# A change to a kernel

A Trainium2 kernel in Tile. Each change is traced through the code before it is run; then its result is given, and at the end why.

## The inputs

From the reference program:

~~~python
D_MODEL = 1024
BATCH = 1
SEQ = 256
DEPTH = 2
N_MIXERS = 2
HEAD_DIM = 64
N_HEADS = D_MODEL // HEAD_DIM
ATTN_WIDTH = N_HEADS * HEAD_DIM
ROPE_THETA = 10000.0
NORM_EPS = 1e-6
NSA_KV_HEADS = 2
NSA_GROUP = N_HEADS // NSA_KV_HEADS
NSA_KV_WIDTH = NSA_KV_HEADS * HEAD_DIM
NSA_BRANCHES = 3
CMP_LEN = 32
CMP_STRIDE = 16
CMP_HIDDEN = 256
SLC_LEN = 64
SLC_TOP = 16
WIN_LEN = 512
NSA_IN = ATTN_WIDTH + 6 * NSA_KV_WIDTH + ATTN_WIDTH + NSA_BRANCHES * N_HEADS
SLC_Q_BLOCK = 32
WIN_Q_BLOCK = 128
DIL_PATTERNS = ((128, 1), (512, 4), (2048, 16))
DIL_GROUP_HEADS = (N_HEADS - 2 * (N_HEADS // 3), N_HEADS // 3, N_HEADS // 3)
DIL_IN = 4 * ATTN_WIDTH
DIL_Q_BLOCK = 32
kernel_name = "hybrid_nsa_dilated_adaln_trunk"
_drawn_inputs = setup_inputs
def setup_inputs(seed: int = 0) -> dict:
    key = jax.random.key(seed)
    ks = jax.random.split(key, 16)
    n_a = len(range(0, DEPTH, N_MIXERS))
    n_b = len(range(1, DEPTH, N_MIXERS))
    D = D_MODEL
    def nrm(k, shape, s):
        return jax.random.normal(k, shape, jnp.float32) * s
    return {
        "x": nrm(ks[0], (BATCH, SEQ, D), 1.0),
        "c": nrm(ks[1], (BATCH, D), 1.0),
        "norm_g": 1.0 + nrm(ks[2], (DEPTH, D), 0.05),
        "ada_w": nrm(ks[3], (DEPTH, D, 3 * D), 0.5 * D ** -0.5),
        "ada_b": nrm(ks[4], (DEPTH, 3 * D), 0.02),
        "nsa_w_in": nrm(ks[5], (n_a, D, NSA_IN), D ** -0.5),
        "nsa_pe_k": nrm(ks[6], (n_a, CMP_LEN, HEAD_DIM), 0.1),
        "nsa_pe_v": nrm(ks[7], (n_a, CMP_LEN, HEAD_DIM), 0.1),
        "nsa_ck_w1": nrm(ks[8], (n_a, CMP_LEN * HEAD_DIM, CMP_HIDDEN), (CMP_LEN * HEAD_DIM) ** -0.5),
        "nsa_ck_w2": nrm(ks[9], (n_a, CMP_HIDDEN, HEAD_DIM), CMP_HIDDEN ** -0.5),
        "nsa_cv_w1": nrm(ks[10], (n_a, CMP_LEN * HEAD_DIM, CMP_HIDDEN), (CMP_LEN * HEAD_DIM) ** -0.5),
        "nsa_cv_w2": nrm(ks[11], (n_a, CMP_HIDDEN, HEAD_DIM), CMP_HIDDEN ** -0.5),
        "nsa_w_out": nrm(ks[12], (n_a, ATTN_WIDTH, D), ATTN_WIDTH ** -0.5),
        "dil_w_in": nrm(ks[13], (n_b, D, DIL_IN), D ** -0.5),
        "dil_w_out": nrm(ks[14], (n_b, ATTN_WIDTH, D), ATTN_WIDTH ** -0.5),
        "final_g": 1.0 + nrm(ks[15], (D,), 0.05),
    }
def setup_inputs(seed=0):
    import zlib
    import numpy as np
    out = dict(_drawn_inputs(seed))
    spreads = {}
    factors = {'norm_g': 5.12,
     'ada_b': 4.402,
     'nsa_pe_k': 8.0,
     'nsa_pe_v': 8.0,
     'nsa_ck_w1': 4.085,
     'nsa_ck_w2': 4.026}
    for name, (base, spread) in spreads.items():
        noise = np.random.default_rng([zlib.crc32(name.encode()), seed]).standard_normal(out[name].shape)
        drawn = base * np.exp(spread * noise) if base else spread * noise
        out[name] = jnp.asarray(drawn.astype(out[name].dtype))
    for name, factor in factors.items():
        out[name] = (out[name] * factor).astype(out[name].dtype)
    return out
~~~

## The kernel

This version passes the check below.

~~~python
import math
from contextlib import ExitStack
import concourse.bass as bass
import concourse.tile as tile
from concourse import mybir
from concourse._compat import with_exitstack
F32 = mybir.dt.float32
F32R = mybir.dt.float32r
AF = mybir.ActivationFunctionType
ALU = mybir.AluOpType
AX = mybir.AxisListType
T, D, NH, DH = 256, 1024, 16, 64
EPS = 1e-6
NEG = -1e30
CO = {}
_off = 0
for _n, _w in (("ident", 128), ("rope", 256), ("causal", 256), ("g0", 256), ("g1", 256), ("g2", 256),
               ("cmask", 32), ("bd", 8), ("sel", 32), ("ginv", 3), ("gsel", 512)):
    CO[_n] = (_off, _off + _w)
    _off += _w
CW = _off
GRP = (0, 6, 11, 16)
def const_table():
    import numpy as np
    t = np.zeros((128, CW), np.float32)
    def put(n, a):
        t[:, CO[n][0]:CO[n][1]] = a.reshape(128, -1)
    put("ident", np.eye(128, dtype=np.float32))
    half = DH // 2
    inv = np.float32(10000.0) ** (-np.arange(half, dtype=np.float32) / np.float32(half))
    ang = np.arange(T, dtype=np.float32)[:, None] * inv[None, :]
    co, si = np.cos(ang), np.sin(ang)
    tab = np.concatenate([co, co, -si, si], axis=1).reshape(2, 128, 128)
    put("rope", np.ascontiguousarray(tab.transpose(1, 0, 2)))
    q = np.arange(128)[:, None] + 128
    s = np.arange(256)[None, :]
    d = q - s
    neg = np.float32(NEG)
    zero = np.float32(0)
    put("causal", np.where(d >= 0, zero, neg))
    put("g0", np.where((d >= 0) & (d <= 128), zero, neg))
    put("g1", np.where((d >= 0) & (d % 4 == 0), zero, neg))
    put("g2", np.where((d >= 0) & (d % 16 == 0), zero, neg))
    tt = (np.arange(128)[:, None, None] + 128 * np.arange(2)[None, :, None])
    n = np.arange(16)[None, None, :]
    put("cmask", np.where((16 * n + 31 <= tt) & (n < 15), zero, neg))
    p = np.arange(128)[:, None]
    put("bd", (p // 16 == np.arange(8)[None, :]).astype(np.float32))
    put("sel", (p % 32 == np.arange(32)[None, :]).astype(np.float32))
    put("ginv", np.broadcast_to(np.array([1 / 6, 1 / 5, 1 / 5], np.float32), (128, 3)))
    gs = np.zeros((128, 4, 128), np.float32)
    for j, (a, b) in enumerate(((0, 0), (1, 1), (1, 2), (2, 2))):
        gs[a, j, :64] = 1
        gs[b, j, 64:] = 1
    put("gsel", gs)
    return t
@with_exitstack
def trunk_kernel(ctx: ExitStack, tc: tile.TileContext, x, c, norm_g, ada_w, ada_b, w_in, pe_k, pe_v,
                 ck1, ck2, cv1, cv2, w_out, dw_in, dw_out, final_g, consts, out):
    nc = tc.nc
    PS = bass.MemoryType.PSUM
    one = ctx.enter_context(tc.tile_pool(name="one", bufs=1))
    wk = ctx.enter_context(tc.tile_pool(name="wk", bufs=2))
    pp = ctx.enter_context(tc.tile_pool(name="pp", bufs=1, space=PS))
    ctx.enter_context(tc.manual_schedule(engines={mybir.EngineType.SP}))
    V, S, G, PE = nc.vector, nc.scalar, nc.gpsimd, nc.tensor
    uid = [0]
    BUFS = {"a4": 11, "hl4": 3, "w2": 7, "pt": 4, "raw": 5, "wh": 4, "wl": 4, "w1": 4, "sm": 8}
    def sb(shape, tag, dt=F32):
        uid[0] += 1
        return wk.tile(shape, dt, name=f"{tag}_{uid[0]}", tag=tag, bufs=BUFS[tag])
    def cst(shape, name, dt=F32):
        return one.tile(shape, dt, name=name)
    PB = {"lin": 3, "s": 2, "t": 2, "o": 1}
    def ps(tag, shape=(128, 512), dt=F32):
        uid[0] += 1
        return pp.tile(list(shape), dt, name=f"ps{tag}_{uid[0]}", tag=tag, bufs=PB[tag])
    def f32(ap):
        return ap.bitcast(F32)
    def split(raw, dve_share=0.25):
        h, l = sb(list(raw.shape), "wh", F32R), sb(list(raw.shape), "wl", F32R)
        S.activation(h, raw, AF.Copy)
        n = raw.shape[-1]
        a = int(round(n * dve_share / 16)) * 16
        if a:
            V.tensor_tensor(l[..., :a], raw[..., :a], f32(h[..., :a]), op=ALU.subtract)
        if a < n:
            G.tensor_tensor(l[..., a:], raw[..., a:], f32(h[..., a:]), op=ALU.subtract)
        return h, l
    vec = cst([72, 128], "vec")
    nc.sync.dma_start(vec[0:8, :], c.rearrange("o (k p) -> (o k) p", p=128))
    ct = cst([128, CW], "ct")
    nc.sync.dma_start(ct[:, 0:128], consts[:, 0:128])
    ident = ct[:, 0:128]
    nc.scalar.dma_start(vec[8:24, :], norm_g.rearrange("l (k p) -> (l k) p", p=128))
    nc.scalar.dma_start(vec[24:72, :], ada_b.rearrange("l (k p) -> (l k) p", p=128))
    xs = [cst([128, D], f"x{i}") for i in range(2)]
    for i in range(2):
        nc.sync.dma_start(xs[i], x[128 * i:128 * (i + 1), :])
    def cc(n, a=0, b=None):
        lo, hi = CO[n]
        return ct[:, lo + a:(hi if b is None else lo + b)]
    ones = cst([128, 128], "ones")
    V.memset(ones, 1.0)
    mhalf = cst([128, 1], "mhalf")
    V.memset(mhalf, -0.5)
    identr = cst([128, 128], "identr", F32R)
    V.tensor_copy(identr, ident)
    adav = ada_w.rearrange("l (k p) (s n) -> l p k s n", p=128, s=3)
    front = {}
    def load_front(k):
        rows = slice(128 * k, 128 * (k + 1))
        a = []
        for b in range(2):
            t_ = sb([128, 4, 2, 128], "a4")
            for s in range(2):
                nc.sync.dma_start(t_[:, :, s, :], adav[0, :, 4 * b:4 * b + 4, s, 128 * k:128 * (k + 1)])
            a.append(t_)
        r1 = sb([128, 944], "raw")
        nc.sync.dma_start(r1[:, 0:640], w_in[rows, 0:640])
        nc.sync.dma_start(r1[:, 640:688], w_in[rows, 2816:2864])
        nc.sync.dma_start(r1[:, 688:944], w_in[rows, 1024:1280])
        r2 = sb([128, 512], "raw")
        nc.sync.dma_start(r2, w_in[rows, 1280:1792])
        front[k] = a, r1, r2
    pv = ps("t")
    PE.transpose(pv[:, 0:72], vec, ident[0:72, 0:72])
    vT = cst([128, 72], "vT")
    V.tensor_copy(vT, pv[:, 0:72])
    cs = cst([128, 8], "cs")
    ce = cst([128, 8], "ce")
    S.activation(ce, vT[:, 0:8], AF.Exp, scale=-1.0)
    V.tensor_scalar(ce, ce, 1.0, None, op0=ALU.add)
    V.reciprocal(ce, ce)
    V.tensor_tensor(cs, ce, vT[:, 0:8], op=ALU.mult)
    b1 = cst([128, 2, 8], "b1")
    for l in range(2):
        V.tensor_scalar(b1[:, l, :], vT[:, 24 + 24 * l + 8:24 + 24 * l + 16], 1.0, None, op0=ALU.add)
    def bshift(l, k):
        return vT[:, 24 + 24 * l + k:24 + 24 * l + k + 1]
    def gcol(l, k):
        return vT[:, 8 + 8 * l + k:8 + 8 * l + k + 1]
    Acol = cst([128, 2, 8], "Acol")
    Bcol = cst([128, 2, 8], "Bcol")
    def normed(xt):
        t_ = sb([128, D], "a4")
        ss = sb([128, 4], "sm")
        S.activation(t_, xt, AF.Square, accum_out=ss[:, 0:1])
        G.tensor_scalar(ss[:, 1:2], ss[:, 0:1], 1.0 / D, EPS, op0=ALU.mult, op1=ALU.add)
        G.tensor_tensor(ss[:, 2:3], ss[:, 1:2], mhalf, op=ALU.pow)
        return t_, ss[:, 2:3]
    hHt = cst([128, 8, T], "hH", F32R)
    hLt = cst([128, 8, T], "hL", F32R)
    xnT = [sb([128, 4, T], "a4") for _ in range(2)]
    xn = []
    for i in range(2):
        t_, r = normed(xs[i])
        V.tensor_scalar(t_, xs[i], r, None, op0=ALU.mult)
        xn.append(t_)
    for kk in range(4):
        p = ps("t")
        for j in range(2):
            for i in range(2):
                PE.transpose(p[:, j * 256 + i * 128:j * 256 + (i + 1) * 128],
                             xn[i][:, (2 * kk + j) * 128:(2 * kk + j + 1) * 128], ident)
        S.activation(xnT[kk // 2][:, 2 * (kk % 2):2 * (kk % 2) + 2, :], p.rearrange("p (a b) -> p a b", a=2), AF.Copy)
    acc = {}
    for i in range(2):
        acc["A", i] = ps("lin")
    acc["B", 0] = ps("lin")
    acc["B", 1] = ps("o")
    for i in range(2):
        acc["C", i] = ps("s")
    for k in range(8):
        load_front(k)
    for k in range(8):
        a, r1, r2 = front[k]
        g = sb([128, 2, 128], "w1")
        V.tensor_scalar(g, a[0][:, 0], cs[:, 0:1], None, op0=ALU.mult)
        for r in range(1, 8):
            V.scalar_tensor_tensor(g, a[r // 4][:, r % 4], cs[:, r:r + 1], g, op0=ALU.mult, op1=ALU.add)
        pc = ps("t")
        for s in range(2):
            PE.matmul(pc[:, s:s + 1], g[:, s, :], ones[:, 0:1], start=True, stop=True)
        V.tensor_scalar(Bcol[:, 0, k:k + 1], pc[:, 0:1], bshift(0, k), None, op0=ALU.add)
        V.tensor_scalar(Acol[:, 0, k:k + 1], pc[:, 1:2], b1[:, 0, k:k + 1], gcol(0, k), op0=ALU.add, op1=ALU.mult)
        hf = sb([128, T], "w1")
        V.tensor_scalar(hf, xnT[k // 4][:, k % 4, :], Acol[:, 0, k:k + 1], Bcol[:, 0, k:k + 1],
                        op0=ALU.mult, op1=ALU.add)
        S.activation(hHt[:, k, :], hf, AF.Copy)
        V.tensor_tensor(hLt[:, k, :], hf, f32(hHt[:, k, :]), op=ALU.subtract)
        w1h, w1l = split(r1, 0.0)
        w2h, w2l = split(r2, 0.0)
        for n, wh, wl, lo, hi in (("A", w1h, w1l, 0, 512), ("B", w1h, w1l, 512, 944), ("C", w2h, w2l, 0, 512)):
            for i in range(2):
                tk = slice(128 * i, 128 * (i + 1))
                o = acc[n, i][:, 0:hi - lo]
                PE.matmul(o, hHt[:, k, tk], wh[:, lo:hi], start=(k == 0), stop=False)
                PE.matmul(o, hLt[:, k, tk], wh[:, lo:hi], start=False, stop=False)
                PE.matmul(o, hHt[:, k, tk], wl[:, lo:hi], start=False, stop=(k == 7))
    nc.sync.dma_start(ct[:, 128:CW], consts[:, 128:CW])
    def load_chunk(w, lo, hi):
        ts = []
        for b in range(4):
            r = sb([128, 2, hi - lo], "raw")
            nc.sync.dma_start(r, w[256 * b:256 * (b + 1), lo:hi].rearrange("(k p) n -> p k n", p=128))
            ts.append(r)
        return ts
    def lin_tok(ts, n, share=0.25):
        hs = [split(r, share) for r in ts]
        for i in range(2):
            o = ps("lin")[:, 0:n]
            tk = slice(128 * i, 128 * (i + 1))
            for k in range(8):
                h, l = hs[k // 2]
                kk = k % 2
                PE.matmul(o, hHt[:, k, tk], h[:, kk, :], start=(k == 0), stop=False)
                PE.matmul(o, hLt[:, k, tk], h[:, kk, :], start=False, stop=False)
                PE.matmul(o, hHt[:, k, tk], l[:, kk, :], start=False, stop=(k == 7))
            yield o
    def split_chunk(ts, share=0.25):
        return [split(r, share) for r in ts]
    def lin_feat(hs, b):
        o = ps("lin")[:, 0:T]
        cb = slice(128 * b, 128 * (b + 1))
        for k in range(8):
            h, l = hs[k // 2]
            kk = k % 2
            PE.matmul(o, h[:, kk, cb], hHt[:, k, :], start=(k == 0), stop=False)
            PE.matmul(o, h[:, kk, cb], hLt[:, k, :], start=False, stop=False)
            PE.matmul(o, l[:, kk, cb], hHt[:, k, :], start=False, stop=(k == 7))
        return o
    def rope(src, i, n):
        lo = CO["rope"][0] + 128 * i
        cosb = ct[:, lo:lo + 64][:, None, :].to_broadcast([128, n, 64])
        s0 = ct[:, lo + 64:lo + 96][:, None, :].to_broadcast([128, n, 32])
        s1 = ct[:, lo + 96:lo + 128][:, None, :].to_broadcast([128, n, 32])
        t1 = sb([128, n, 64], "w2")
        t2 = sb([128, n, 64], "w2")
        V.tensor_tensor(t1, src, cosb, op=ALU.mult)
        V.tensor_tensor(t2[:, :, 0:32], src[:, :, 32:64], s0, op=ALU.mult)
        V.tensor_tensor(t2[:, :, 32:64], src[:, :, 0:32], s1, op=ALU.mult)
        G.tensor_tensor(t1, t1, t2, op=ALU.add)
        return t1
    def q_stack(src, i, n, dst):
        qf = rope(src, i, n)
        hl = sb([128, n, 128], "hl4", F32R)
        S.activation(hl[:, :, 0:64], qf, AF.Copy)
        G.tensor_tensor(hl[:, :, 64:128], qf, f32(hl[:, :, 0:64]), op=ALU.subtract)
        for a, m, d in dst:
            p = ps("t", dt=F32R).rearrange("p (a b) -> p a b", a=4)
            for j in range(m):
                PE.transpose(p[:, j, :], hl[:, a + j, :], identr)
            V.tensor_copy(d[:, :, 128 * i:128 * (i + 1)], f32(p[:, 0:m, :]))
    def k_stack(src, i, n, dst):
        kf = rope(src, i, n)
        kb = kf[:, :, None, :].to_broadcast([128, n, 2, 64])
        kh = sb([128, n, 2, 64], "hl4", F32R)
        kl = sb([128, n, 2, 64], "hl4", F32R)
        S.activation(kh, kb, AF.Copy)
        G.tensor_tensor(kl, kb, f32(kh), op=ALU.subtract)
        for a, dH, dL in dst:
            for srct, d, eng in ((kh, dH, 0), (kl, dL, 1)):
                p = ps("t", dt=F32R).rearrange("p (a b) -> p a b", a=4)
                for j in range(4):
                    PE.transpose(p[:, j, :], srct[:, a + j].rearrange("p a b -> p (a b)"), identr)
                d = d[:, :, 128 * i:128 * (i + 1)]
                if eng:
                    S.activation(d, f32(p), AF.Copy)
                else:
                    V.tensor_copy(d, f32(p))
    gHt = cst([128, 8, T], "gH", F32R)
    gLt = cst([128, 8, T], "gL", F32R)
    qst = [sb([128, 4, T], "a4", F32R) for _ in range(4)]
    kHH = sb([128, 2, 2, T], "a4", F32R)
    kLL = sb([128, 2, 2, T], "a4", F32R)
    qpT = [sb([128, 4, T], "a4") for _ in range(2)]
    v0 = cst([128, 2, 2, 2, 64], "v0")
    ge = cst([128, 2, NH, 3], "ge")
    AK = [cst([128, 2, 288], f"ak{j}") for j in range(2)]
    for j in range(2):
        G.memset(AK[j][:, :, 255:288], 0.0)
    cd = [sb([128, 4, 2, 64], "w2") for i in range(2)]
    def q_plain(src, i, n, pr):
        qp = sb([128, n, 64], "w2")
        S.activation(qp, src, AF.Copy)
        a = 0
        while a < n // 2:
            pa = pr + a
            m = min(n // 2 - a, 4 - pa % 4)
            p = ps("t").rearrange("p (a b) -> p a b", a=4)
            for j in range(m):
                PE.transpose(p[:, j, :], qp[:, 2 * (a + j):2 * (a + j) + 2, :].rearrange("p a b -> p (a b)"), ident)
            S.activation(qpT[pa // 4][:, pa % 4:pa % 4 + m, 128 * i:128 * (i + 1)], p[:, 0:m, :], AF.Copy)
            a += m
    for i in range(2):
        B = acc["B", i]
        q2 = B[:, 0:128].rearrange("p (h d) -> p h d", d=64)
        S.activation(ge[:, i].rearrange("p a b -> p (a b)"), B[:, 128:176], AF.Exp, scale=-1.0)
        V.tensor_scalar(ge[:, i], ge[:, i], 1.0, None, op0=ALU.add)
        S.activation(cd[i], B[:, 176:432].rearrange("p (a d) -> p a d", d=64)[:, :, None, :].to_broadcast([128, 4, 2, 64]),
                     AF.Copy)
        q_plain(q2, i, 2, 4)
        q_stack(q2, i, 2, [(0, 2, qst[2][:, 0:2, :])])
    for i in range(2):
        C = acc["C", i].rearrange("p (s kv g d) -> p s kv g d", s=2, kv=2, g=2)
        S.activation(v0[:, i], C[:, :, 1], AF.Copy)
        kt = sb([128, 4, 64], "w2")
        S.activation(kt.rearrange("p (s g) d -> p s g d", s=2), C[:, :, 0], AF.Copy)
        k_stack(kt, i, 4, [(0, kHH.rearrange("p s g t -> p (s g) t"), kLL.rearrange("p s g t -> p (s g) t"))])
    for i in range(2):
        A = acc["A", i].rearrange("p (h d) -> p h d", d=64)
        q_plain(A, i, 8, 0)
        q_stack(A, i, 8, [(0, 4, qst[0]), (4, 4, qst[1])])
    for i, o in enumerate(lin_tok(load_chunk(w_in, 640, 1024), 384)):
        q6 = o.rearrange("p (h d) -> p h d", d=64)
        q_plain(q6, i, 6, 5)
        q_stack(q6, i, 6, [(0, 2, qst[2][:, 2:4, :]), (2, 4, qst[3])])
    def load_w1(w):
        ts = []
        for b in range(4):
            r = sb([128, 4, 256], "raw")
            nc.sync.dma_start(r, w[512 * b:512 * (b + 1), :].rearrange("(k p) n -> p k n", p=128))
            ts.append(r)
        return ts
    pe2 = cst([32, 128], "pe2")
    nc.scalar.dma_start(pe2[0:16, :], pe_k.rearrange("(j r) d -> j (r d)", r=2))
    nc.scalar.dma_start(pe2[16:32, :], pe_v.rearrange("(j r) d -> j (r d)", r=2))
    w2d = cst([128, 2, 2, 64], "w2d")
    w2v = cst([128, 2, 64], "w2v")
    ck2v = ck2.rearrange("(b p) d -> p b d", p=128)
    for j in range(2):
        nc.scalar.dma_start(w2d[:, :, j, :], ck2v)
    nc.scalar.dma_start(w2v, cv2.rearrange("(b p) d -> p b d", p=128))
    w1 = [load_w1(ck1), load_w1(cv1)]
    pt = ps("t")
    PE.transpose(pt[:, 0:32], pe2, ident[0:32, 0:32])
    peT = cst([128, 2, 16], "peT")
    V.tensor_copy(peT, pt[:, 0:32].rearrange("p (a b) -> p a b", a=2))
    h1T = ps("o").rearrange("p (kv b m) -> p kv b m", kv=2, b=8)
    for kv in range(2):
        p = ps("t").rearrange("p (g t) -> p g t", g=2)
        for g in range(2):
            for i in range(2):
                PE.transpose(p[:, g, 128 * i:128 * (i + 1)], cd[i][:, 2 * kv + g].rearrange("p a b -> p (a b)"), ident)
        S.activation(AK[kv][0:64, :, 0:256], p[0:64], AF.Copy)
        S.activation(AK[kv][64:128, :, 0:255], p[64:128, :, 1:256], AF.Copy)
        blk = sb([128, 16, 2, 16], "w2")
        av = AK[kv].rearrange("p g (n s r) -> p g n s r", s=8, r=2)
        for b in range(2):
            src = av[:, :, b:16 + b, :, 0].rearrange("p g n s -> p s g n")
            for g in range(2):
                V.tensor_tensor(blk[:, 8 * b:8 * b + 8, g], src[:, :, g],
                                peT[:, kv, 8 * b:8 * b + 8][:, :, None].to_broadcast([128, 8, 16]), op=ALU.add)
        ph = ps("s")
        for j in range(16):
            q = j % 4
            PE.matmul(ph[32 * q:32 * q + 32, 0:256], blk[:, j].rearrange("p a b -> p (a b)"),
                      w1[kv][j // 4][:, j % 4, :], start=(j < 4), stop=(j >= 12), skip_group_check=True)
        h1 = sb([128, 256], "w1")
        S.activation(h1, ph[:, 0:256], AF.Copy)
        for b in range(2):
            PE.matmul(h1T[:, kv, b, 0:32], h1[:, 128 * b:128 * (b + 1)], cc("sel"), start=True, stop=True)
    hv = h1T[:, :, 0:2, :]
    e1 = cst([128, 2, 2, 32], "e1")
    sl = cst([128, 2, 2, 32], "sl")
    S.activation(e1, hv, AF.Exp, scale=-1.0)
    V.tensor_scalar(e1, e1, 1.0, None, op0=ALU.add)
    V.reciprocal(e1, e1)
    V.tensor_tensor(sl, hv, e1, op=ALU.mult)
    svd = sb([128, 4, 8, 16], "w2")
    G.tensor_copy(svd, sl[:, 1].rearrange("p b (g n) -> p (b g) n", g=2)[:, :, None, :].to_broadcast([128, 4, 8, 16]))
    pk = ps("t")
    for b in range(2):
        PE.matmul(pk[:, 0:32], w2d[:, b].rearrange("p a d -> p (a d)"), sl[:, 0, b, :], start=(b == 0), stop=(b == 1))
    kbd = cst([128, 2, 32], "kbd")
    G.memset(kbd, 0.0)
    for j in range(2):
        V.tensor_copy(kbd[64 * j:64 * j + 64, :, 16 * j:16 * j + 16],
                      pk[64 * j:64 * j + 64, 0:32].rearrange("p (g n) -> p g n", g=2))
    vbd = sb([128, 2, 8, 64], "a4")
    for g in range(2):
        pvv = ps("o")
        for b in range(2):
            PE.matmul(pvv[:, 0:64], svd[:, 2 * b + g].rearrange("p a b -> p (a b)"), w2v[:, b, :],
                      start=(b == 0), stop=(b == 1))
        V.tensor_tensor(vbd[:, g], pvv[:, 0:64][:, None, :].to_broadcast([128, 8, 64]),
                        cc("bd")[:, :, None].to_broadcast([128, 8, 64]), op=ALU.mult)
    pcT = cst([128, 2, T], "pcT")
    for i in range(2):
        tk = slice(128 * i, 128 * (i + 1))
        p = ps("s")
        for a in range(8):
            PE.matmul(p[:, 32 * a:32 * a + 32], qpT[a // 4][:, a % 4, tk], kbd[:, a // 4, :], start=True, stop=True)
        sc = sb([128, 16, 16], "w1")
        pvw = p[:, 0:256].rearrange("p (h n) -> p h n", h=16)
        V.scalar_tensor_tensor(sc, pvw, 0.125, cc("cmask", 16 * i, 16 * i + 16)[:, None, :].to_broadcast([128, 16, 16]),
                               op0=ALU.mult, op1=ALU.add)
        mx = sb([128, 4, 16], "sm")
        V.tensor_reduce(mx[:, 0], sc, axis=AX.X, op=ALU.max)
        V.tensor_scalar(mx[:, 0], mx[:, 0], -1e29, None, op0=ALU.max)
        V.tensor_tensor(sc, sc, mx[:, 0][:, :, None].to_broadcast([128, 16, 16]), op=ALU.subtract)
        S.activation(sc, sc, AF.Exp)
        V.tensor_reduce(mx[:, 1], sc, axis=AX.X, op=ALU.add)
        V.tensor_scalar(mx[:, 1], mx[:, 1], 0.5, None, op0=ALU.max)
        V.tensor_tensor(mx[:, 2], mx[:, 1], ge[:, i, :, 0], op=ALU.mult)
        V.reciprocal(mx[:, 3], mx[:, 2])
        V.tensor_tensor(sc, sc, mx[:, 3][:, :, None].to_broadcast([128, 16, 16]), op=ALU.mult)
        p = ps("t")
        for g in range(2):
            PE.transpose(p[:, 128 * g:128 * g + 128], sc[:, 8 * g:8 * g + 8, :].rearrange("p a b -> p (a b)"), ident)
        S.activation(pcT[:, :, tk], p[:, 0:256].rearrange("p (g t) -> p g t", g=2), AF.Copy)
    causal = cc("causal")
    zr = [sb([128, 4, T], "a4") for _ in range(2)]
    def z0_block(hs, p):
        o = lin_feat(hs, p % 4)
        th = sb([128, T], "w1")
        S.activation(th, o, AF.Tanh, scale=0.5)
        V.scalar_tensor_tensor(zr[p // 4][:, p % 4, :], th, 1.0, o, op0=ALU.add, op1=ALU.mult)
    def pair0(pr):
        g = pr // 4
        for i in range(2):
            W = 128 * (i + 1)
            tk = slice(128 * i, 128 * (i + 1))
            nb = i + 1
            am = sb([128, 2, 2], "sm")
            den = sb([128, 2, 2], "sm")
            pts = []
            for hh in range(2):
                h = 2 * pr + hh
                sp = ps("s")[:, 0:2 * W].rearrange("p (s w) -> p s w", s=2)
                q_ = qst[h // 4][:, h % 4, tk]
                PE.matmul(sp, q_, kHH[:, :, g, 0:W], start=True, stop=False)
                PE.matmul(sp, q_, kLL[:, :, g, 0:W], start=False, stop=True)
                pt = sb([128, 2, 256], "pt")
                for s in range(2):
                    V.tensor_tensor_reduce(pt[:, s, 0:W], sp[:, s], causal[:, 256 - W:256], -0.125, 3e38,
                                           op0=ALU.add, op1=ALU.min, accum_out=am[:, hh, s:s + 1])
                    S.activation(pt[:, s, 0:W], pt[:, s, 0:W], AF.Exp, scale=-1.0, bias=am[:, hh, s:s + 1],
                                 accum_out=den[:, hh, s:s + 1])
                pts.append(pt)
            rr = sb([128, 2, 2], "sm")
            V.tensor_tensor(rr, den, ge[:, i, 2 * pr:2 * pr + 2, 1:3], op=ALU.mult)
            V.reciprocal(rr, rr)
            o = ps("o")
            for hh in range(2):
                pt = pts[hh]
                for s in range(2):
                    G.tensor_scalar(pt[:, s, 0:W], pt[:, s, 0:W], rr[:, hh, s:s + 1], 0.0, op0=ALU.mult, op1=ALU.add)
                p = ps("t").rearrange("p (a b) -> p a b", a=4)
                for s in range(2):
                    for b in range(nb):
                        PE.transpose(p[:, nb * s + b, :], pt[:, s, 128 * b:128 * (b + 1)], ident)
                pT = sb([128, 4, 128], "w2")
                if hh:
                    S.activation(pT[:, 0:2 * nb], p[:, 0:2 * nb], AF.Copy)
                else:
                    V.tensor_copy(pT[:, 0:2 * nb], p[:, 0:2 * nb])
                for s in range(2):
                    for b in range(nb):
                        PE.matmul(o[64 * hh:64 * hh + 64, 0:128], v0[:, b, s, g, :], pT[:, nb * s + b, :],
                                  start=(s == 0 and b == 0), stop=False, skip_group_check=True)
            PE.matmul(o[:, 0:128], vbd[:, g, 2 * (pr % 4):2 * (pr % 4) + 2, :].rearrange("p a d -> p (a d)"),
                      pcT[:, g, tk], start=False, stop=True, skip_group_check=True)
            gf = sb([128, 128], "w1")
            V.scalar_tensor_tensor(gf, o[:, 0:128], 0.5, zr[pr // 4][:, pr % 4, tk], op0=ALU.mult, op1=ALU.mult)
            S.activation(gHt[:, pr, tk], gf, AF.Copy)
            V.tensor_tensor(gLt[:, pr, tk], gf, f32(gHt[:, pr, tk]), op=ALU.subtract)
    def gemv(l, lo):
        g = sb([128, 512], "w2")
        for b in range(4):
            r = sb([128, 2, 512], "raw")
            nc.sync.dma_start(r, ada_w[l, 256 * b:256 * (b + 1), lo:lo + 512].rearrange("(k p) n -> p k n", p=128))
            for kk in range(2):
                k = 2 * b + kk
                if k == 0:
                    V.tensor_scalar(g, r[:, kk], cs[:, 0:1], None, op0=ALU.mult)
                else:
                    V.scalar_tensor_tensor(g, r[:, kk], cs[:, k:k + 1], g, op0=ALU.mult, op1=ALU.add)
        return g
    def bcast_row(dst, row):
        nc.sync.dma_start(dst, bass.AP(tensor=row.tensor, offset=row.offset, ap=[[0, 128], [1, D]]))
    gate = cst([128, D], "gate")
    def make_gate(l, n):
        if n == 0:
            bcast_row(gate, ada_b[l, 2 * D:3 * D])
        g = gemv(l, 2048 + 512 * n)
        p = ps("lin")
        PE.matmul(p, ones, g, start=True, stop=True)
        cols = slice(512 * n, 512 * (n + 1))
        V.tensor_tensor(gate[:, cols], p, gate[:, cols], op=ALU.add)
    def make_AB(l, q):
        g = gemv(l, 512 * q)
        p = ps("lin")
        for j in range(4):
            PE.matmul(p[:, j:j + 1], g[:, 128 * j:128 * (j + 1)], ones[:, 0:1], start=True, stop=True)
        kk = slice(4 * (q % 2), 4 * (q % 2) + 4)
        lo = 24 + 24 * l + 4 * q
        if q < 2:
            V.tensor_tensor(Bcol[:, l, kk], p[:, 0:4], vT[:, lo:lo + 4], op=ALU.add)
        else:
            V.tensor_tensor(Acol[:, l, kk], p[:, 0:4], b1[:, l, kk], op=ALU.add)
            V.tensor_tensor(Acol[:, l, kk], Acol[:, l, kk], vT[:, 8 * l + 4 * q:8 * l + 4 * q + 4], op=ALU.mult)
    for pr in range(8):
        if pr % 4 == 0:
            zh = split_chunk(load_chunk(w_in, 1792 + 128 * pr, 1792 + 128 * pr + 512))
        z0_block(zh, pr)
        pair0(pr)
        if pr < 2:
            make_gate(0, pr)
        elif pr < 6:
            make_AB(1, pr - 2)
    def out_proj(w, after):
        oacc = {(n, i): ps("s" if (n, i) == (1, 1) else "lin") for i in range(2) for n in range(2)}
        def step(k, i):
            h, lo = hs[k]
            tk = slice(128 * i, 128 * (i + 1))
            for n in range(2):
                cols = slice(512 * n, 512 * (n + 1))
                o = oacc[n, i]
                PE.matmul(o, gHt[:, k, tk], h[:, cols], start=(k == 0), stop=False)
                PE.matmul(o, gLt[:, k, tk], h[:, cols], start=False, stop=False)
                PE.matmul(o, gHt[:, k, tk], lo[:, cols], start=False, stop=(k == 7))
        hs = {}
        for k in range(8):
            r = sb([128, D], "raw")
            nc.sync.dma_start(r, w[128 * k:128 * (k + 1), :])
            hs[k] = split(r, 0.5)
            step(k, 0)
            if k < 4:
                step(k, 1)
        for i in range(2):
            if i:
                for k in range(4, 8):
                    step(k, 1)
            for n in range(2):
                cols = slice(512 * n, 512 * (n + 1))
                t_ = sb([128, 512], "w2")
                V.tensor_tensor(t_, oacc[n, i], gate[:, cols], op=ALU.mult)
                V.tensor_tensor(xs[i][:, cols], xs[i][:, cols], t_, op=ALU.add)
            after(i)
    def norm1(i):
        t_, r = normed(xs[i])
        V.tensor_scalar(t_, xs[i], r, None, op0=ALU.mult)
        tk = slice(128 * i, 128 * (i + 1))
        for kk in range(2):
            p = ps("t").rearrange("p (a b) -> p a b", a=4)
            for j in range(4):
                k = 4 * kk + j
                PE.transpose(p[:, j, :], t_[:, 128 * k:128 * (k + 1)], ident)
            for j in range(4):
                k = 4 * kk + j
                hf = sb([128, 128], "w1")
                V.tensor_scalar(hf, p[:, j, :], Acol[:, 1, k:k + 1], Bcol[:, 1, k:k + 1], op0=ALU.mult, op1=ALU.add)
                S.activation(hHt[:, k, tk], hf, AF.Copy)
                V.tensor_tensor(hLt[:, k, tk], hf, f32(hHt[:, k, tk]), op=ALU.subtract)
    out_proj(w_out, norm1)
    o32 = [sb([128, 4, T], "a4") for _ in range(2)]
    am1 = cst([128, 2, NH], "am1")
    den1 = cst([128, 2, NH], "den1")
    def proj1(lo):
        for o in lin_tok(load_chunk(dw_in, lo, lo + 512), 512):
            yield o.rearrange("p (h d) -> p h d", d=64)
    def heads1(cq):
        kh = [sb([128, 4, T], "a4", F32R) for _ in range(2)]
        kl = [sb([128, 4, T], "a4", F32R) for _ in range(2)]
        for i, o in enumerate(proj1(1024 + 512 * cq)):
            k_stack(o, i, 8, [(0, kh[0], kl[0]), (4, kh[1], kl[1])])
        qq = [sb([128, 4, T], "a4", F32R) for _ in range(2)]
        for i, o in enumerate(proj1(512 * cq)):
            q_stack(o, i, 8, [(0, 4, qq[0]), (4, 4, qq[1])])
        v1 = sb([128, 2, 8, 64], "a4")
        for i, o in enumerate(proj1(2048 + 512 * cq)):
            S.activation(v1[:, i], o, AF.Copy)
        for ph in range(4):
            pr = 4 * cq + ph
            for i in range(2):
                W = 128 * (i + 1)
                nb = i + 1
                tk = slice(128 * i, 128 * (i + 1))
                pt = sb([128, 2, 256], "pt")
                rr = sb([128, 2], "sm")
                for hh in range(2):
                    hl = 2 * ph + hh
                    h = 2 * pr + hh
                    gi = 0 if h < GRP[1] else (1 if h < GRP[2] else 2)
                    mk = cc(f"g{gi}")
                    sp = ps("s")[:, 0:W]
                    PE.matmul(sp, qq[hl // 4][:, hl % 4, tk], kh[hl // 4][:, hl % 4, 0:W], start=True, stop=False)
                    PE.matmul(sp, qq[hl // 4][:, hl % 4, tk], kl[hl // 4][:, hl % 4, 0:W], start=False, stop=True)
                    V.tensor_tensor_reduce(pt[:, hh, 0:W], sp, mk[:, 256 - W:256], -0.125, 3e38, op0=ALU.add,
                                           op1=ALU.min, accum_out=am1[:, i, h:h + 1])
                    S.activation(pt[:, hh, 0:W], pt[:, hh, 0:W], AF.Exp, scale=-1.0, bias=am1[:, i, h:h + 1],
                                 accum_out=den1[:, i, h:h + 1])
                V.reciprocal(rr, den1[:, i, 2 * pr:2 * pr + 2])
                for hh in range(2):
                    G.tensor_scalar(pt[:, hh, 0:W], pt[:, hh, 0:W], rr[:, hh:hh + 1], 0.0, op0=ALU.mult, op1=ALU.add)
                p = ps("t").rearrange("p (a b) -> p a b", a=4)
                for hh in range(2):
                    for b in range(nb):
                        PE.transpose(p[:, nb * hh + b, :], pt[:, hh, 128 * b:128 * (b + 1)], ident)
                pT = sb([128, 4, 128], "w2")
                if i:
                    S.activation(pT[:, 0:2 * nb], p[:, 0:2 * nb], AF.Copy)
                else:
                    V.tensor_copy(pT[:, 0:2 * nb], p[:, 0:2 * nb])
                o = ps("o")
                for hh in range(2):
                    for b in range(nb):
                        PE.matmul(o[64 * hh:64 * hh + 64, 0:128], v1[:, b, 2 * ph + hh, :], pT[:, nb * hh + b, :],
                                  start=(b == 0), stop=(b == nb - 1), skip_group_check=True)
                S.activation(o32[pr // 4][:, pr % 4, tk], o[:, 0:128], AF.Copy)
    heads1(0)
    make_gate(1, 0)
    make_gate(1, 1)
    heads1(1)
    alT = cst([3, T], "alT")
    pal = ps("t")
    for i in range(2):
        a = sb([128, 2, 16], "sm")
        w_ = sb([128, 16], "sm")
        V.tensor_reduce(w_[:, 0:1], am1[:, i], axis=AX.X, op=ALU.min)
        S.activation(a[:, 0], am1[:, i], AF.Exp, scale=-1.0, bias=w_[:, 0:1])
        V.tensor_tensor(a[:, 1], a[:, 0], den1[:, i], op=ALU.mult)
        for gi in range(3):
            V.tensor_reduce(w_[:, 4 + gi:5 + gi], a[:, 1, GRP[gi]:GRP[gi + 1]], axis=AX.X, op=ALU.add)
        V.tensor_tensor(w_[:, 8:11], w_[:, 4:7], cc("ginv"), op=ALU.mult)
        V.tensor_reduce(w_[:, 1:2], w_[:, 8:11], axis=AX.X, op=ALU.add)
        V.reciprocal(w_[:, 2:3], w_[:, 1:2])
        V.tensor_scalar(w_[:, 12:15], w_[:, 8:11], w_[:, 2:3], 3.0, op0=ALU.mult, op1=ALU.mult)
        PE.transpose(pal[0:3, 128 * i:128 * (i + 1)], w_[:, 12:15], ident)
    V.tensor_copy(alT, pal[0:3, 0:T])
    aB = cst([128, 4, T], "aB")
    for half in range(2):
        p = ps("t").rearrange("p (a t) -> p a t", a=2)
        for j in range(2):
            PE.matmul(p[:, j, :], ct[0:3, CO["gsel"][0] + 128 * (2 * half + j):CO["gsel"][0] + 128 * (2 * half + j + 1)],
                      alT, start=True, stop=True)
        S.activation(aB[:, 2 * half:2 * half + 2, :], p, AF.Copy, scale=0.5)
    PG = (0, 0, 0, 1, 1, 2, 3, 3)
    for pr in range(8):
        if pr % 4 == 0:
            zh = split_chunk(load_chunk(dw_in, 3072 + 128 * pr, 3072 + 128 * pr + 512))
        o = lin_feat(zh, pr % 4)
        th = sb([128, T], "w1")
        S.activation(th, o, AF.Tanh, scale=0.5)
        V.scalar_tensor_tensor(th, th, 1.0, o, op0=ALU.add, op1=ALU.mult)
        ao = sb([128, T], "w1")
        G.tensor_tensor(ao, o32[pr // 4][:, pr % 4, :], aB[:, PG[pr], :], op=ALU.mult)
        V.tensor_tensor(th, th, ao, op=ALU.mult)
        S.activation(gHt[:, pr, :], th, AF.Copy)
        V.tensor_tensor(gLt[:, pr, :], th, f32(gHt[:, pr, :]), op=ALU.subtract)
    fg = sb([128, D], "a4")
    bcast_row(fg, final_g)
    def finish(i):
        y, r = normed(xs[i])
        V.scalar_tensor_tensor(y, xs[i], r, fg, op0=ALU.mult, op1=ALU.mult)
        nc.sync.dma_start(out[0, 128 * i:128 * (i + 1), :], y)
    out_proj(dw_out, finish)
_INS = ["x", "c", "norm_g", "ada_w", "ada_b", "nsa_w_in", "nsa_pe_k", "nsa_pe_v", "nsa_ck_w1", "nsa_ck_w2",
        "nsa_cv_w1", "nsa_cv_w2", "nsa_w_out", "dil_w_in", "dil_w_out", "final_g"]
_DROP = {"x", "nsa_w_in", "nsa_pe_k", "nsa_pe_v", "nsa_ck_w1", "nsa_ck_w2", "nsa_cv_w1", "nsa_cv_w2", "nsa_w_out",
         "dil_w_in", "dil_w_out"}
_OUTS = [((1, 256, 1024), "float32")]
def build_program(arrays_only=False, **inputs):
    import numpy as _np
    arrays = {}
    for name in _INS:
        a = _np.ascontiguousarray(inputs[name])
        if name in _DROP:
            a = a[0]
        arrays[f"in_{name}_dram"] = a
    arrays["in_consts_dram"] = const_table()
    return arrays
def kernel(**inputs):
    import numpy as _np
    import concourse.bacc as _bacc
    import concourse.tile as _tile
    from concourse import mybir as _mybir
    from concourse.bass_utils import run_bass_kernel_spmd as _run
    nc = _bacc.Bacc("TRN2", target_bir_lowering=False, num_devices=1)
    arrays = build_program(**inputs)
    args = [nc.dram_tensor(n, a.shape, _mybir.dt.from_np(a.dtype), kind="ExternalInput").ap()
            for n, a in arrays.items()]
    for i, (shape, dtype) in enumerate(_OUTS):
        args.append(nc.dram_tensor(f"out_{i}_dram", shape, _mybir.dt.from_np(_np.dtype(dtype)),
                                   kind="ExternalOutput").ap())
    with _tile.TileContext(nc) as tc:
        trunk_kernel(tc, *args)
    r = _run(nc, [arrays], core_ids=[0])
    got = tuple(r.results[0][f"out_{i}_dram"] for i in range(len(_OUTS)))
    return got[0]
~~~

## The check

Each version is built for the chip and then run in the instruction-level simulator with its race detector on. The run must end, and the outputs must be finite and agree with the reference within bounds. A version can fail by a data race, a semaphore race, a deadlock, NaN or inf, wrong values, a read of memory that it has not written, or a refusal by the build. The simulator fills memory that was never written with NaN and refuses most reads of bytes that still belong to an earlier tile. Tile gives a tile its slot at its first write; tiles of one tag take their slots in the order in which the code first writes them, while other ready work may be reordered; a deadlock over slots is found when the kernel is built.

## Change 1, to the kernel above

~~~diff
--- before.py
+++ after.py
@@ -65,7 +65,7 @@
     ctx.enter_context(tc.manual_schedule(engines={mybir.EngineType.SP}))
     V, S, G, PE = nc.vector, nc.scalar, nc.gpsimd, nc.tensor
     uid = [0]
-    BUFS = {"a4": 11, "hl4": 3, "w2": 7, "pt": 4, "raw": 5, "wh": 4, "wl": 4, "w1": 4, "sm": 8}
+    BUFS = {"a4": 11, "hl4": 3, "w2": 7, "pt": 4, "raw": 5, "wh": 4, "wl": 4, "w1": 6, "sm": 8}
     def sb(shape, tag, dt=F32):
         uid[0] += 1
         return wk.tile(shape, dt, name=f"{tag}_{uid[0]}", tag=tag, bufs=BUFS[tag])
@@ -175,13 +175,18 @@
         load_front(k)
     for k in range(8):
         a, r1, r2 = front[k]
-        g = sb([128, 2, 128], "w1")
-        V.tensor_scalar(g, a[0][:, 0], cs[:, 0:1], None, op0=ALU.mult)
-        for r in range(1, 8):
-            V.scalar_tensor_tensor(g, a[r // 4][:, r % 4], cs[:, r:r + 1], g, op0=ALU.mult, op1=ALU.add)
+        g = [sb([128, 2, 128], "w1") for _ in range(2)]
+        for r in range(4):
+            for b in range(2):
+                q = 4 * b + r
+                if r == 0:
+                    V.tensor_scalar(g[b], a[b][:, r], cs[:, q:q + 1], None, op0=ALU.mult)
+                else:
+                    V.scalar_tensor_tensor(g[b], a[b][:, r], cs[:, q:q + 1], g[b], op0=ALU.mult, op1=ALU.add)
         pc = ps("t")
         for s in range(2):
-            PE.matmul(pc[:, s:s + 1], g[:, s, :], ones[:, 0:1], start=True, stop=True)
+            for b in range(2):
+                PE.matmul(pc[:, s:s + 1], g[b][:, s, :], ones[:, 0:1], start=(b == 0), stop=(b == 1))
         V.tensor_scalar(Bcol[:, 0, k:k + 1], pc[:, 0:1], bshift(0, k), None, op0=ALU.add)
         V.tensor_scalar(Acol[:, 0, k:k + 1], pc[:, 1:2], b1[:, 0, k:k + 1], gcol(0, k), op0=ALU.add, op1=ALU.mult)
         hf = sb([128, T], "w1")
@@ -277,13 +282,12 @@
     qpT = [sb([128, 4, T], "a4") for _ in range(2)]
     v0 = cst([128, 2, 2, 2, 64], "v0")
     ge = cst([128, 2, NH, 3], "ge")
-    AK = [cst([128, 2, 288], f"ak{j}") for j in range(2)]
+    AK = [sb([128, 2, 288], "hl4") for j in range(2)]
     for j in range(2):
         G.memset(AK[j][:, :, 255:288], 0.0)
-    cd = [sb([128, 4, 2, 64], "w2") for i in range(2)]
-    def q_plain(src, i, n, pr):
-        qp = sb([128, n, 64], "w2")
-        S.activation(qp, src, AF.Copy)
+    cda = sb([128, 2, 4, 2, 64], "a4")
+    cd = [cda[:, i] for i in range(2)]
+    def q_plain(qp, i, n, pr):
         a = 0
         while a < n // 2:
             pa = pr + a
@@ -293,29 +297,47 @@
                 PE.transpose(p[:, j, :], qp[:, 2 * (a + j):2 * (a + j) + 2, :].rearrange("p a b -> p (a b)"), ident)
             S.activation(qpT[pa // 4][:, pa % 4:pa % 4 + m, 128 * i:128 * (i + 1)], p[:, 0:m, :], AF.Copy)
             a += m
+    def q_copy(src, n):
+        qp = sb([128, n, 64], "w2" if n > 4 else "w1")
+        S.activation(qp, src, AF.Copy)
+        return qp
+    qp0, qp8, kts = [], [], []
     for i in range(2):
         B = acc["B", i]
-        q2 = B[:, 0:128].rearrange("p (h d) -> p h d", d=64)
+        qp8.append(q_copy(B[:, 0:128].rearrange("p (h d) -> p h d", d=64), 2))
         S.activation(ge[:, i].rearrange("p a b -> p (a b)"), B[:, 128:176], AF.Exp, scale=-1.0)
         V.tensor_scalar(ge[:, i], ge[:, i], 1.0, None, op0=ALU.add)
         S.activation(cd[i], B[:, 176:432].rearrange("p (a d) -> p a d", d=64)[:, :, None, :].to_broadcast([128, 4, 2, 64]),
                      AF.Copy)
-        q_plain(q2, i, 2, 4)
-        q_stack(q2, i, 2, [(0, 2, qst[2][:, 0:2, :])])
-    for i in range(2):
+    for i in range(2):
+        qp0.append(q_copy(acc["A", i].rearrange("p (h d) -> p h d", d=64), 8))
         C = acc["C", i].rearrange("p (s kv g d) -> p s kv g d", s=2, kv=2, g=2)
-        S.activation(v0[:, i], C[:, :, 1], AF.Copy)
-        kt = sb([128, 4, 64], "w2")
-        S.activation(kt.rearrange("p (s g) d -> p s g d", s=2), C[:, :, 0], AF.Copy)
-        k_stack(kt, i, 4, [(0, kHH.rearrange("p s g t -> p (s g) t"), kLL.rearrange("p s g t -> p (s g) t"))])
-    for i in range(2):
-        A = acc["A", i].rearrange("p (h d) -> p h d", d=64)
-        q_plain(A, i, 8, 0)
-        q_stack(A, i, 8, [(0, 4, qst[0]), (4, 4, qst[1])])
-    for i, o in enumerate(lin_tok(load_chunk(w_in, 640, 1024), 384)):
-        q6 = o.rearrange("p (h d) -> p h d", d=64)
+        kt = sb([128, 4, 64], "w1")
+        V.tensor_copy(kt.rearrange("p (s g) d -> p s g d", s=2), C[:, :, 0])
+        kts.append(kt)
+        V.tensor_copy(v0[:, i], C[:, :, 1])
+    zh = split_chunk(load_chunk(w_in, 1792, 2304))
+    qrest = load_chunk(w_in, 640, 1024)
+    for i in range(2):
+        k_stack(kts[i], i, 4, [(0, kHH.rearrange("p s g t -> p (s g) t"), kLL.rearrange("p s g t -> p (s g) t"))])
+    for i in range(2):
+        q_stack(qp0[i], i, 8, [(0, 4, qst[0]), (4, 4, qst[1])])
+        q_plain(qp0[i], i, 8, 0)
+    zr = [sb([128, 4, T], "a4") for _ in range(2)]
+    def z0_block(hs, p):
+        o = lin_feat(hs, p % 4)
+        th = sb([128, T], "w1")
+        S.activation(th, o, AF.Tanh, scale=0.5)
+        V.scalar_tensor_tensor(zr[p // 4][:, p % 4, :], th, 1.0, o, op0=ALU.add, op1=ALU.mult)
+    for p_ in range(4):
+        z0_block(zh, p_)
+    for i in range(2):
+        q_stack(qp8[i], i, 2, [(0, 2, qst[2][:, 0:2, :])])
+        q_plain(qp8[i], i, 2, 4)
+    for i, o in enumerate(lin_tok(qrest, 384)):
+        q6 = q_copy(o.rearrange("p (h d) -> p h d", d=64), 6)
+        q_stack(q6, i, 6, [(0, 2, qst[2][:, 2:4, :]), (2, 4, qst[3])])
         q_plain(q6, i, 6, 5)
-        q_stack(q6, i, 6, [(0, 2, qst[2][:, 2:4, :]), (2, 4, qst[3])])
     def load_w1(w):
         ts = []
         for b in range(4):
@@ -411,12 +433,6 @@
             PE.transpose(p[:, 128 * g:128 * g + 128], sc[:, 8 * g:8 * g + 8, :].rearrange("p a b -> p (a b)"), ident)
         S.activation(pcT[:, :, tk], p[:, 0:256].rearrange("p (g t) -> p g t", g=2), AF.Copy)
     causal = cc("causal")
-    zr = [sb([128, 4, T], "a4") for _ in range(2)]
-    def z0_block(hs, p):
-        o = lin_feat(hs, p % 4)
-        th = sb([128, T], "w1")
-        S.activation(th, o, AF.Tanh, scale=0.5)
-        V.scalar_tensor_tensor(zr[p // 4][:, p % 4, :], th, 1.0, o, op0=ALU.add, op1=ALU.mult)
     def pair0(pr):
         g = pr // 4
         for i in range(2):
@@ -452,10 +468,7 @@
                     for b in range(nb):
                         PE.transpose(p[:, nb * s + b, :], pt[:, s, 128 * b:128 * (b + 1)], ident)
                 pT = sb([128, 4, 128], "w2")
-                if hh:
-                    S.activation(pT[:, 0:2 * nb], p[:, 0:2 * nb], AF.Copy)
-                else:
-                    V.tensor_copy(pT[:, 0:2 * nb], p[:, 0:2 * nb])
+                S.activation(pT[:, 0:2 * nb], p[:, 0:2 * nb], AF.Copy)
                 for s in range(2):
                     for b in range(nb):
                         PE.matmul(o[64 * hh:64 * hh + 64, 0:128], v0[:, b, s, g, :], pT[:, nb * s + b, :],
@@ -465,18 +478,18 @@
             gf = sb([128, 128], "w1")
             V.scalar_tensor_tensor(gf, o[:, 0:128], 0.5, zr[pr // 4][:, pr % 4, tk], op0=ALU.mult, op1=ALU.mult)
             S.activation(gHt[:, pr, tk], gf, AF.Copy)
-            V.tensor_tensor(gLt[:, pr, tk], gf, f32(gHt[:, pr, tk]), op=ALU.subtract)
+            G.tensor_tensor(gLt[:, pr, tk], gf, f32(gHt[:, pr, tk]), op=ALU.subtract)
     def gemv(l, lo):
-        g = sb([128, 512], "w2")
+        g = [sb([128, 512], "w2") for _ in range(2)]
         for b in range(4):
             r = sb([128, 2, 512], "raw")
             nc.sync.dma_start(r, ada_w[l, 256 * b:256 * (b + 1), lo:lo + 512].rearrange("(k p) n -> p k n", p=128))
             for kk in range(2):
                 k = 2 * b + kk
-                if k == 0:
-                    V.tensor_scalar(g, r[:, kk], cs[:, 0:1], None, op0=ALU.mult)
+                if b == 0:
+                    V.tensor_scalar(g[kk], r[:, kk], cs[:, k:k + 1], None, op0=ALU.mult)
                 else:
-                    V.scalar_tensor_tensor(g, r[:, kk], cs[:, k:k + 1], g, op0=ALU.mult, op1=ALU.add)
+                    V.scalar_tensor_tensor(g[kk], r[:, kk], cs[:, k:k + 1], g[kk], op0=ALU.mult, op1=ALU.add)
         return g
     def bcast_row(dst, row):
         nc.sync.dma_start(dst, bass.AP(tensor=row.tensor, offset=row.offset, ap=[[0, 128], [1, D]]))
@@ -486,14 +499,16 @@
             bcast_row(gate, ada_b[l, 2 * D:3 * D])
         g = gemv(l, 2048 + 512 * n)
         p = ps("lin")
-        PE.matmul(p, ones, g, start=True, stop=True)
+        for b in range(2):
+            PE.matmul(p, ones, g[b], start=(b == 0), stop=(b == 1))
         cols = slice(512 * n, 512 * (n + 1))
         V.tensor_tensor(gate[:, cols], p, gate[:, cols], op=ALU.add)
     def make_AB(l, q):
         g = gemv(l, 512 * q)
         p = ps("lin")
         for j in range(4):
-            PE.matmul(p[:, j:j + 1], g[:, 128 * j:128 * (j + 1)], ones[:, 0:1], start=True, stop=True)
+            for b in range(2):
+                PE.matmul(p[:, j:j + 1], g[b][:, 128 * j:128 * (j + 1)], ones[:, 0:1], start=(b == 0), stop=(b == 1))
         kk = slice(4 * (q % 2), 4 * (q % 2) + 4)
         lo = 24 + 24 * l + 4 * q
         if q < 2:
@@ -502,9 +517,10 @@
             V.tensor_tensor(Acol[:, l, kk], p[:, 0:4], b1[:, l, kk], op=ALU.add)
             V.tensor_tensor(Acol[:, l, kk], Acol[:, l, kk], vT[:, 8 * l + 4 * q:8 * l + 4 * q + 4], op=ALU.mult)
     for pr in range(8):
-        if pr % 4 == 0:
-            zh = split_chunk(load_chunk(w_in, 1792 + 128 * pr, 1792 + 128 * pr + 512))
-        z0_block(zh, pr)
+        if pr == 2:
+            zh = split_chunk(load_chunk(w_in, 2304, 2816))
+            for p_ in range(4, 8):
+                z0_block(zh, p_)
         pair0(pr)
         if pr < 2:
             make_gate(0, pr)
@@ -559,7 +575,7 @@
     am1 = cst([128, 2, NH], "am1")
     den1 = cst([128, 2, NH], "den1")
     def proj1(lo):
-        for o in lin_tok(load_chunk(dw_in, lo, lo + 512), 512):
+        for o in lin_tok(load_chunk(dw_in, lo, lo + 512), 512, 0.6):
             yield o.rearrange("p (h d) -> p h d", d=64)
     def heads1(cq):
         kh = [sb([128, 4, T], "a4", F32R) for _ in range(2)]
@@ -630,7 +646,7 @@
         V.tensor_scalar(w_[:, 12:15], w_[:, 8:11], w_[:, 2:3], 3.0, op0=ALU.mult, op1=ALU.mult)
         PE.transpose(pal[0:3, 128 * i:128 * (i + 1)], w_[:, 12:15], ident)
     V.tensor_copy(alT, pal[0:3, 0:T])
-    aB = cst([128, 4, T], "aB")
+    aB = sb([128, 4, T], "a4")
     for half in range(2):
         p = ps("t").rearrange("p (a t) -> p a t", a=2)
         for j in range(2):
@@ -640,7 +656,7 @@
     PG = (0, 0, 0, 1, 1, 2, 3, 3)
     for pr in range(8):
         if pr % 4 == 0:
-            zh = split_chunk(load_chunk(dw_in, 3072 + 128 * pr, 3072 + 128 * pr + 512))
+            zh = split_chunk(load_chunk(dw_in, 3072 + 128 * pr, 3072 + 128 * pr + 512), 0.6)
         o = lin_feat(zh, pr % 4)
         th = sb([128, T], "w1")
         S.activation(th, o, AF.Tanh, scale=0.5)
@@ -685,7 +701,7 @@
     for i, (shape, dtype) in enumerate(_OUTS):
         args.append(nc.dram_tensor(f"out_{i}_dram", shape, _mybir.dt.from_np(_np.dtype(dtype)),
                                    kind="ExternalOutput").ap())
-    with _tile.TileContext(nc) as tc:
+    with _tile.TileContext(nc, schedule_with_timeline_sim=True) as tc:
         trunk_kernel(tc, *args)
     r = _run(nc, [arrays], core_ids=[0])
     got = tuple(r.results[0][f"out_{i}_dram"] for i in range(len(_OUTS)))
~~~

### Trace

1. Hunks in order.
- `w1` bufs 4 to 6.
- Front loop: `g` becomes two `w1` tiles; `pc` columns accumulate two matmuls.
- `AK` moves from `cst` to tag `hl4`; `cd` becomes one `a4` tile `cda`; `q_plain` loses its copy.
- `q_copy` is added; the accumulators are evacuated early; `kt` moves to `w1`; `zh` and `qrest` load early; `zr` and `z0_block` move up.
- `pair0`: `pT` is copied on ScalarE only; `gLt` is written by GpSimd.
- `gemv`, `make_gate`, `make_AB`: two `w2` partial sums.
- The second `zh` chunk is formed at `pr == 2`.
- Split shares become 0.6; `aB` moves to `a4`; the context gets `schedule_with_timeline_sim=True`.

2. Front loop arithmetic. With `q = 4 * b + r`, `a[b][:, r]` is row block 4b+r, matched with `cs[:, q]`; b=1, r=3 gives q=7. All eight blocks are summed across `g[0]` and `g[1]`. In `pc`, column 0 opens and closes (b=0 start, b=1 stop) before column 1 starts. The Trainium skill, "PSUM — Partial Sum Buffer", says a first matmul clears the written-bits over the bank but leaves the data. Column 0 is finished by then, so its value survives. `make_AB` loops b inside j and closes the same way. Each trip needs three `w1` tiles of six.

3. Tag `hl4`, three slots. `AK[0]` and `AK[1]` are now `sb([128, 2, 288], "hl4")`. Their first write is `G.memset(AK[j][:, :, 255:288], 0.0)`, which stands before every other `hl4` write. Tiles of one tag are first written in code order, so they take slots 1 and 2. Size fits: 2×288×4 = 2304 bytes, against 4096 for `kh` at n=8.

4. When are those slots released? The last reader of `AK[kv]` is `V.tensor_tensor(blk[...], src[:, :, g], ...)` in the `kv` loop. That read follows `S.activation(AK[kv][0:64, :, 0:256], p[0:64], AF.Copy)`, where `p = ps("t")` is written by the transposes of `cd`. So the release of `AK[0]` needs a first write of a `t` PSUM tile that comes late in code order.

5. Next `hl4` users. The first is `k_stack(kts[0], 0, 4, ...)`, which allocates `kh` and `kl`, both `"hl4"`. `S.activation(kh, kb, AF.Copy)` takes slot 3. `G.tensor_tensor(kl, kb, f32(kh), op=ALU.subtract)` needs a fourth slot. Can one come free? This instruction reads `kh`, so `kh` cannot be released before `kl` is written. The `AK` slots are the only other candidates.

6. Can the `AK` work run ahead of `k_stack`? Its data are ready early: `cd[i]` comes from `acc["B", i]`, and `peT` from `pe2`. The tag order is the obstacle. `k_stack` writes two `t` tiles per call, for `(kh, dH, 0)` and `(kl, dL, 1)`. The second is first written by `PE.transpose(p[:, j, :], srct[:, a + j]...)` with `srct = kl`. In code order it precedes `pt = ps("t")` for `peT` and the `p = ps("t")` of the `kv` loop. Those later tiles cannot be first written before it.

7. The cycle, written out. The write of `kl` (i=0) waits for an `hl4` slot. A slot needs the release of `AK[0]` or `AK[1]`. That release needs the `blk` adds, which need the copy into `AK` from the `kv` loop's `t` tile. That tile's first write waits behind the `t` tile holding the transposes of `kl`. Those transposes read `kl`. A second chain agrees: `blk` is a `w2` tile, ordered after `t1` and `t2` of `rope` in the later calls; `t1` of `k_stack` i=0 is held until `kl` is written, and seven slots cannot hold all the `t1`, `qp0` and `q6` tiles that would stay live in between. Could the memsets be postponed instead? No, since `AK` precedes `kh` and `kl` in the `hl4` order. The cycle holds on every schedule. In the passing version `AK` sat in the `one` pool and `kh`, `kl` had three slots to themselves.

8. Tag `a4`, eleven slots, in order of first write after the front loop: `cda` (1), `kHH`, `kLL` (3), `qst[0]`, `qst[1]` (5), `qpT[0]` (6), `zr[0]` (7), `qst[2]` (8), `qpT[1]` (9), `qst[3]` (10), `vbd` (11). `cda` is released after the `kv` loop and `qpT` after the `pcT` loop, so `zr[1]` at `pr == 2` finds a slot. Later, `o32` (2), `aB` and `fg` are few once the `heads1` tiles are gone. This tag closes.

9. Tag `w1`, six slots: `qp8` ×2 and `kts` ×2 are held, four in all. In code order `k_stack` releases `kts` before `z0_block`, so `th` of `z0_block` rotates in the remaining four. `qp8` is released by `q_stack(qp8[i], ...)` and `q_plain(qp8[i], i, 2, 4)`. No shortage arises from this tag by itself.

10. Tags `raw`, `wh`, `wl`. `zh` loads four `raw` tiles, which `split` frees; `qrest` takes four more as they free up. `zh` holds all four `wh` and `wl` slots until `z0_block(zh, 3)`. Its `ps("lin")` tiles need the `acc` slots, and these are freed by the early `q_copy` and `cd` copies. `lin_tok(qrest, 384)` splits afterwards. The order is consistent.

11. `zr` coverage. Blocks 0–3 use columns 1792–2304 and write `zr[0]`. Blocks 4–7 use 2304–2816 and write `zr[1]` at `pr == 2`, before `pair0(4)` first reads `zr[1]`. The columns match `1792 + 128 * pr` for pr=0 and 4.

12. Operands. `G.tensor_tensor(gLt..., gf, f32(gHt...))` has SBUF operands only, which is what GpSimd is limited to. The new `V.tensor_copy` reads from `C` take one PSUM input each, while ScalarE's `q_copy` reads `acc["A", i]` in another bank. Share 0.6 on n=512 gives a = round(19.2)×16 = 304, inside the row. In `gemv`, b=0 initialises `g[0]` with k=0 and `g[1]` with k=1; the later b add k=2..7.

13. Space. `w1` gains 2×1024 bytes per partition; `AK` (4608 bytes) and `aB` (4096 bytes) leave the `one` pool. The total falls. The handling of `schedule_with_timeline_sim` is not among the printed lines.

14. Weighing. The arithmetic and the other tags close. The `hl4` cycle of steps 3–7 is certain: two of three slots are pinned by `AK`, and `k_stack` needs two at once. A deadlock over slots is found when the kernel is built, so it should come before any simulated fault. The forecast is a deadlock at the write of `kl` in the first `k_stack`.

Verdict before the run: it deadlocks (chance of passing: 3 in 100).

### Result

The version deadlocked.

~~~text
DeadlockException: Deadlock detected!
Tile wh_191_933 (needed by I-935, InstActivation from kernel.py::82) is waiting for a slot of tag 'wh' of pool 'wk' (bufs=4); all of that tag's slots are held by wh_135_661, wh_137_666, wh_139_671, wh_141_676.
Tile raw_216_1065 (needed by I-1066, InstDMACopy from kernel.py::345) is waiting for a slot of tag 'raw' of pool 'wk' (bufs=5); all of that tag's slots are held by raw_143_681, raw_144_683, raw_145_685, raw_146_687, raw_215_1063.
Tile hl4_150_696 (needed by I-698, InstTensorTensor from kernel.py::266) is waiting for a slot of tag 'hl4' of pool 'wk' (bufs=3); all of that tag's slots are held by hl4_122_628, hl4_123_629, hl4_149_695.
Tile pslin_179_873 (needed by I-874, InstMatmult from kernel.py::234) is waiting for a slot of tag 'lin' of pool 'pp' (bufs=3); all of that tag's slots are held by pslin_173_789, pslin_175_817, pslin_177_845.
Tile w2_182_902 (needed by I-904, InstTensorTensor from kernel.py::246) is waiting for a slot of tag 'w2' of pool 'wk' (bufs=7); all of that tag's slots are held by w2_127_643, w2_129_648, w2_147_689, w2_153_711, w2_159_733, w2_165_760, w2_181_901.
If the tiles on a line above must be live at the same time, raise bufs= for their tag or give some of them another tag.
  line 704, in kernel: with _tile.TileContext(nc, schedule_with_timeline_sim=True) as tc:
~~~

## Trying a fix

Steps 3 to 7 found this fault. In the message, `hl4_122_628` and `hl4_123_629` are the two `AK` tiles, `hl4_149_695` is `kh`, and `hl4_150_696` is the waiting `kl`. The memsets must follow the last `hl4` write of the stacks, which keeps `AK` in that tag.

~~~diff
--- before.py
+++ after.py
@@ -283,7 +283,4 @@
     v0 = cst([128, 2, 2, 2, 64], "v0")
     ge = cst([128, 2, NH, 3], "ge")
-    AK = [sb([128, 2, 288], "hl4") for j in range(2)]
-    for j in range(2):
-        G.memset(AK[j][:, :, 255:288], 0.0)
     cda = sb([128, 2, 4, 2, 64], "a4")
     cd = [cda[:, i] for i in range(2)]
@@ -360,4 +357,7 @@
     peT = cst([128, 2, 16], "peT")
     V.tensor_copy(peT, pt[:, 0:32].rearrange("p (a b) -> p a b", a=2))
+    AK = [sb([128, 2, 288], "hl4") for j in range(2)]
+    for j in range(2):
+        G.memset(AK[j][:, :, 255:288], 0.0)
     h1T = ps("o").rearrange("p (kv b m) -> p kv b m", kv=2, b=8)
     for kv in range(2):
~~~

Each `k_stack` then needs two of three `hl4` slots, and `AK` takes two only after every stack before the `kv` loop; `heads1` comes after its last read. No bytes are added. In code order the live counts stay within bounds: `w2` at most four of seven, `w1` five of six, `wh` and `wl` four, `a4` at most ten or eleven. The last three `cv1` loads still wait on `ck1`, as in the passing version. The main risk is an ordering under the new scheduling flag. Chance of passing: 88 in 100.

The patched version passed the check.

The run confirms the move of the `AK` lines; the patched version was not run on a chip. It cures the fault, but gives up the early memsets: `AK` waits for stack slots. "must follow the last `hl4` write of the stacks" is too strict, even with this tag and three slots: `q_stack` takes one `hl4` tile at a time, so on the slot count the memsets need only follow the `kl` write of the last `k_stack` before the `kv` loop. Two counts are wrong: `w1` peaks at four, not five, and `a4` "at most ten or eleven" leaves out sixteen front-load tiles. No second place shows the slip.

## Why change 1 failed

The statement of the check gives the rule: a tile takes its slot at its first write, in code order within a tag. A slot returns only after the tile's last use. Before the change `AK` lay in the `one` pool, so its early memset took nothing from the rotating tag. The other four lines of the message likely follow from the same stall; the patch left those tags alone and the check passed.

On a chip. The build stops while the instructions are being ordered, so no program exists and nothing reaches a chip.

The trace in hindsight. Steps 5 to 7 decided it and hold, apart from one phrase of step 7: "`kh`, `kl` had three slots to themselves". The `hl` tile of `q_stack` shares tag `hl4`; the conclusion is unaffected.

The message bears out the `w2` chain of step 7 as well: the seven slots fill with two `qp0` and five `t1` tiles, before any `q6`. Step 13 noted `schedule_with_timeline_sim` as unprinted and rested nothing on it; the patched version keeps that flag and passed. The trace named no second fault, and the run showed none.

To carry over. When a long-lived tile moves from a private pool into a rotating tag, find its first write (a memset counts) and its last read, subtract its slots from `bufs`, and check that every group of tiles of that tag needed at once in between still fits.
